# A change to a kernel

A Trainium2 kernel in Tile. Each change is traced through the code before it is run; then its result is given, and at the end why.

## The inputs

From the reference program:

~~~python
D_MODEL = 1024
BATCH = 1
SEQ = 512
DEPTH = 2
HEAD_DIM = 64
SWA_Q_HEADS = 8
SWA_KV_HEADS = 2
SWA_G = SWA_Q_HEADS // SWA_KV_HEADS
DSA_Q_HEADS = 8
DSA_KV_HEADS = 1
DSA_G = DSA_Q_HEADS // DSA_KV_HEADS
IDX_HEADS = 8
IDX_DIM = 32
TOPK_MAX = 256
WINDOW = 128
BLOCK = 128
ROPE_THETA = 10000.0
PLE_DIM = 256
MIX_WIDTH = (SWA_Q_HEADS + DSA_Q_HEADS) * HEAD_DIM
D_FF = -(-(8 * D_MODEL) // (3 * 256)) * 256
DN_ALPHA = (2 * DEPTH) ** 0.25
DN_BETA = (8 * DEPTH) ** -0.25
LN_EPS = 1e-5
NEG = -1e30
IN_SIZES = (SWA_Q_HEADS * HEAD_DIM, SWA_KV_HEADS * HEAD_DIM, SWA_KV_HEADS * HEAD_DIM,
            DSA_Q_HEADS * HEAD_DIM, DSA_KV_HEADS * HEAD_DIM, DSA_KV_HEADS * HEAD_DIM,
            IDX_HEADS * IDX_DIM, IDX_DIM, IDX_HEADS)
IN_COLS = sum(IN_SIZES)
kernel_name = "hymba_swa_sink_dsa_deepnorm_ple"
_drawn_inputs = setup_inputs
def setup_inputs(seed: int = 0) -> dict:
    key = jax.random.key(seed)
    ks = jax.random.split(key, 20)
    nrm = lambda k, shape, scale: jax.random.normal(k, shape, jnp.float32) * scale
    L = DEPTH
    offs = jax.random.randint(ks[2], (BATCH, 1), 0, 1024)
    positions = (offs + jnp.arange(SEQ)[None, :]).astype(jnp.int32)
    return {
        "x": nrm(ks[0], (BATCH, SEQ, D_MODEL), 1.0),
        "p": nrm(ks[1], (DEPTH, BATCH, SEQ, PLE_DIM), 1.0),
        "positions": positions,
        "ln_in_g": 1.0 + nrm(ks[3], (D_MODEL,), 0.02),
        "ln_in_b": nrm(ks[4], (D_MODEL,), 0.02),
        "w_in": nrm(ks[5], (L, D_MODEL, IN_COLS), D_MODEL ** -0.5),
        "attn_sinks": nrm(ks[6], (L, SWA_Q_HEADS), 0.5),
        "idx_k_g": 1.0 + nrm(ks[7], (L, IDX_DIM), 0.02),
        "idx_k_b": nrm(ks[8], (L, IDX_DIM), 0.02),
        "w_o": nrm(ks[9], (L, MIX_WIDTH, D_MODEL), DN_BETA * MIX_WIDTH ** -0.5),
        "ln1_g": 1.0 + nrm(ks[10], (L, D_MODEL), 0.02),
        "ln1_b": nrm(ks[11], (L, D_MODEL), 0.02),
        "w_gu": nrm(ks[12], (L, D_MODEL, 2 * D_FF), D_MODEL ** -0.5),
        "w_down": nrm(ks[13], (L, D_FF, D_MODEL), DN_BETA * D_FF ** -0.5),
        "w_pg": nrm(ks[14], (L, D_MODEL, D_MODEL), D_MODEL ** -0.5),
        "w_pp": nrm(ks[15], (L, PLE_DIM, D_MODEL), DN_BETA * PLE_DIM ** -0.5),
        "ln2_g": 1.0 + nrm(ks[16], (L, D_MODEL), 0.02),
        "ln2_b": nrm(ks[17], (L, D_MODEL), 0.02),
    }
def setup_inputs(seed=0):
    import zlib
    import numpy as np
    out = dict(_drawn_inputs(seed))
    spreads = {}
    factors = {'ln_in_g': 2.79, 'attn_sinks': 22.689, 'idx_k_g': 8.0, 'idx_k_b': 8.0, 'ln_in_b': 2.898}
    for name, (base, spread) in spreads.items():
        noise = np.random.default_rng([zlib.crc32(name.encode()), seed]).standard_normal(out[name].shape)
        drawn = base * np.exp(spread * noise) if base else spread * noise
        out[name] = __import__('jax').numpy.asarray(drawn.astype(out[name].dtype))
    for name, factor in factors.items():
        out[name] = (out[name] * factor).astype(out[name].dtype)
    return out
~~~

## The kernel

This version passes the check below. Parts that the changes do not touch are left out, as marked.

~~~python
import math
from contextlib import ExitStack, nullcontext
import numpy as np
import concourse.bass as bass
import concourse.tile as tile
from concourse import mybir
from concourse._compat import with_exitstack
F32 = mybir.dt.float32
F32R = mybir.dt.float32r
BF16 = mybir.dt.bfloat16
I32 = mybir.dt.int32
AF = mybir.ActivationFunctionType
OP = mybir.AluOpType
L = 2
S = 512
D = 1024
NT = S // 128
KT = D // 128
HD = 64
NH = 8
IH = 8
ID = 32
TOPK = 128
FF = 2816
PD = 256
EPS = 1e-5
ALPHA = (2 * L) ** 0.25
NEG = -1e30
TAKEN = -3e38
THETA = 10000.0
QA, KA, QB, KB, QI, NIN = 0, 512, 768, 1280, 1408, 1704
NSLOT, NTMP = 28, 12
D_GI, D_KI, D_K, D_Q, AHEAD = 9.0, 13.0, 8.0, 18.0, 2
IDX_PACE, NSTART, R_MAIN, R_TOP = 1.5, 2, 0.75, 0.001
LAG = dict(a=1, b=2)
QS = [("a", 0), ("a", 1), ("b", 0), ("b", 1)]
class Order:
    def __init__(self):
        self.now = 0.0
        self.held = []
    def later(self, delay, fn):
        self.held.append((self.now + delay, fn))
    def tick(self, cost):
        self.now += cost
        while self.held and self.held[0][0] <= self.now:
            self.held.pop(0)[1]()
    def flush(self):
        while self.held:
            self.held.pop(0)[1]()
    def run(self, *streams, credit=True):
        live = [[0.0, n, g, r] for n, (g, r) in enumerate(streams)]
        waited = set()
        while live:
            live.sort(key=lambda e: e[:2])
            for e in live:
                try:
                    c = next(e[2])
                except StopIteration:
                    live.remove(e)
                    break
                if c is None:
                    waited.add(e[1])
                else:
                    c, pace = c if isinstance(c, tuple) else (c, c)
                    if e[1] in waited and not credit:
                        e[0] = max([e[0]] + [o[0] for o in live if o[1] not in waited])
                    waited.discard(e[1])
                    e[0] += pace / e[3]
                    self.tick(c)
                    break
            else:
                assert self.held, "every stream waits"
                self.held.pop(0)[1]()
@with_exitstack
def hybrid_kernel(ctx: ExitStack, tc: tile.TileContext, x, p, positions, ln_in_g, ln_in_b, w_in,
                  attn_sinks, idx_k_g, idx_k_b, w_o, ln1_g, ln1_b, w_gu, w_down, w_pg, w_pp,
                  ln2_g, ln2_b, inv_freq, out):
    nc = tc.nc
    PE, V, A, G, SP = nc.tensor, nc.vector, nc.scalar, nc.gpsimd, nc.sync
    const = ctx.enter_context(tc.tile_pool(name="const", bufs=1))
    wst = ctx.enter_context(tc.tile_pool(name="wst", bufs=3))
    wsp = ctx.enter_context(tc.tile_pool(name="wsp", bufs=5))
    slots = ctx.enter_context(tc.tile_pool(name="slots", bufs=NSLOT))
    tmp = ctx.enter_context(tc.tile_pool(name="tmp", bufs=NTMP))
    small = ctx.enter_context(tc.tile_pool(name="small", bufs=4))
    psum = ctx.enter_context(tc.tile_pool(name="psum", bufs=1, space=bass.MemoryType.PSUM))
    order = Order()
    def bank(tag, bufs, dt=F32):
        return psum.tile([128, 512], dt, name="bank", tag="bank", bufs=8)
    def acc():
        return bank("acc", 4)
    def slot(dt=F32R):
        return slots.tile([128, 512], dt, name="slot", tag="slot")
    def t2k(dt=F32):
        return tmp.tile([128, 512], dt, name="t2k", tag="t2k")
    def sm(n, name):
        return small.tile([128, n], F32, name=name, tag=name)
    def bcast_row(dst, src_ap, off, n):
        return SP.dma_start(dst, bass.AP(tensor=src_ap.tensor, offset=src_ap.offset + off, ap=[[0, 128], [1, n]]))
    posi = const.tile([128, NT], I32, name="posi")
    invf = const.tile([128, 48], F32, name="invf")
    posf = const.tile([128, NT], F32, name="posf")
    sink = const.tile([128, L, NH], F32, name="sink")
    nsink = const.tile([128, L, NH], F32, name="nsink")
    ikg = const.tile([128, L, ID], F32, name="ikg")
    ikb = const.tile([128, L, ID], F32, name="ikb")
    fh = const.tile([128, KT, S], F32R, name="fh")
    fl = const.tile([128, KT, S], F32R, name="fl")
    xt = []
    for t in range(NT):
        xt.append(const.tile([128, D], F32, name=f"x{t}"))
    idf = const.tile([128, 128], F32, name="idf")
    idr = const.tile([128, 128], F32R, name="idr")
    def load_x(t):
        for c in (slice(0, 512), slice(512, D)) if t == 0 else (slice(0, D),):
            SP.dma_start(xt[t][:, c], x[0, t * 128:(t + 1) * 128, c])
    gb4 = t2k()
    for i, row in enumerate((ln_in_g, ln_in_b)):
        SP.dma_start(gb4[2 * i:2 * i + 2], bass.AP(tensor=row.tensor, offset=row.offset, ap=[[512, 2], [1, 512]]))
    load_x(0)
    A.dma_start(posi, bass.AP(tensor=positions.tensor, offset=positions.offset, ap=[[1, 128], [128, NT]]))
    A.dma_start(invf, bass.AP(tensor=inv_freq.tensor, offset=inv_freq.offset, ap=[[0, 128], [1, 48]]))
    gb = {}
    def load_gb(key, g_ap, b_ap, off):
        g_t = const.tile([128, D], F32, name="lng", tag="lng")
        b_t = const.tile([128, D], F32, name="lnb", tag="lnb")
        for dst, src in ((g_t, g_ap), (b_t, b_ap)):
            tc.keep_in_program_order(bcast_row(dst, src, off, D))
        gb[key] = (g_t, b_t)
    wq = []
    def plan(a, *cols, extra=False):
        wq.append((a, cols, extra))
    def rows(w, k, a, c0, c1):
        return w[k * 128:(k + a) * 128, c0:c1]
    def plan_down(w, f):
        wq.append(("raw", w, f))
        for name in ("11", "t1", "21", "t2", "22", "t3", "t4"):
            wq.append(("op", name, name == "t4"))
    GROUPS = ((0, 1), (2, 3), (4, 5), (6, 7), (8, 9), (10,))
    for l in range(L):
        for k, a in ((0, 3), (3, 3), (6, 2)):
            plan(a, rows(w_in[l], k, a, QI, NIN))
        for c in (QA, QA + 256, KA, QB, QB + 256):
            if c == KA:
                for k in range(0, KT, 2):
                    plan(2, rows(w_in[l], k, 2, KA, KA + 256), rows(w_in[l], k, 2, KB, KB + 128))
                continue
            for k in range(0, KT, 4):
                plan(4, rows(w_in[l], k, 4, c, c + 256), extra="halves")
        for k0 in (0, 4):
            for h in range(2):
                for k in range(k0, k0 + 4, 2):
                    plan(2, rows(w_o[l], k, 2, h * 512, (h + 1) * 512))
        for fs in GROUPS:
            for f in fs:
                for c in (f * 256, FF + f * 256):
                    for k in range(0, KT, 4):
                        plan(4, rows(w_gu[l], k, 4, c, c + 256))
            if len(fs) == 2:
                plan_down(w_down[l], fs[0])
            else:
                for h in range(2):
                    plan(2, rows(w_down[l], 2 * fs[0], 2, h * 512, (h + 1) * 512))
        for h in range(2):
            for k in range(0, KT, 2):
                plan(2, rows(w_pg[l], k, 2, h * 512, (h + 1) * 512), extra=h == 1)
            plan(2, rows(w_pp[l], 0, 2, h * 512, (h + 1) * 512), extra=h == 1)
    wst_live, w_live = {}, {}
    W_AHEAD, ST_AHEAD = 5, 3
    X_AT = {1: 1, 3: 2, 4: 3}
    wpos = dict(dma=0, split=0, use=0, room=W_AHEAD)
    quarter = {}
    def w_dma(i):
        if wq[i][0] == "op":
            return
        if wq[i][0] == "raw":
            _, w, f = wq[i]
            for q in ("11", "12", "21", "22"):
                h = int(q[1]) - 1
                quarter[q] = [slot(F32) for _ in range(2)]
                for j in range(2):
                    r = (2 * (f + j) + int(q[0]) - 1) * 128
                    SP.dma_start(quarter[q][j], w[r:r + 128, h * 512:(h + 1) * 512])
            return
        a, cols, _ = wq[i]
        n = sum(ap.shape[1] for ap in cols)
        st = wst.tile([128, 1024], F32, name="wst", tag="wst")
        sv = st[:, :a * n].rearrange("p (a n) -> p a n", a=a)
        o = 0
        for ap in cols:
            SP.dma_start(sv[:, :, o:o + ap.shape[1]], ap.rearrange("(a p) n -> p a n", p=128))
            o += ap.shape[1]
        wst_live[i] = st
        if i in X_AT:
            load_x(X_AT[i])
    def w_split(i):
        if wq[i][0] == "raw":
            return
        if wq[i][0] == "op":
            src = quarter[wq[i][1]]
            wpos["room"] -= 1
            w = wsp.tile([128, 2, 1024], F32R, name="wsp", tag="wsp")
            w = w.rearrange("p s (a n) -> p s a n", a=2)
            for j in range(2):
                A.copy(w[:, 0, j], src[j])
                G.tensor_tensor(w[:, 1, j], src[j], w[:, 0, j], OP.subtract)
            if wq[i][1] == "11":
                quarter["t4"] = src
            if wq[i][1] == "t1":
                with tc.issue_after(quarter["after"]):
# ... lines 211 to 216 left out
        st = wst_live.pop(i)
        if extra is True:
            w = [[slot()[:, :n] for _ in range(a)] for _ in range(2)]
            for k in range(a):
                A.copy(w[0][k], st[:, k * n:(k + 1) * n])
                V.tensor_tensor(w[1][k], st[:, k * n:(k + 1) * n], w[0][k], OP.subtract)
            w_live[i] = w
        elif extra == "halves":
            wpos["room"] -= 1
            w = wsp.tile([128, 2, 1024], F32R, name="wsp", tag="wsp")
            src = st.rearrange("p (m h i) -> p m h i", m=16, h=2)
            dst = [w[:, r].rearrange("p (h m i) -> p m h i", h=2, m=16) for r in range(2)]
            A.copy(dst[0], src)
            G.tensor_tensor(dst[1], src, dst[0], OP.subtract)
            w_live[i] = [[[w[:, r, h * 512 + k * 128:h * 512 + (k + 1) * 128] for h in range(2)]
                          for k in range(a)] for r in range(2)]
        else:
            wpos["room"] -= 1
            w = wsp.tile([128, 2, 1024], F32R, name="wsp", tag="wsp")
            A.copy(w[:, 0, :a * n], st[:, :a * n])
            G.tensor_tensor(w[:, 1, :a * n], st[:, :a * n], w[:, 0, :a * n], OP.subtract)
            w = w[:, :, :a * n].rearrange("p s (a n) -> p s a n", a=a)
            w_live[i] = [[w[:, r, k] for k in range(a)] for r in range(2)]
    def w_sums(after):
        q = quarter
        q["after"] = after
        q["t1"], q["t2"] = ([t2k() for _ in range(2)] for _ in range(2))
        with tc.issue_after(after):
            for j in range(2):
                V.tensor_tensor(q["t1"][j], q["12"][j], q["11"][j], OP.subtract)
                V.tensor_tensor(q["t2"][j], q["22"][j], q["t1"][j], OP.subtract)
                V.tensor_tensor(q["12"][j], q["22"][j], q["12"][j], OP.subtract)
        q["t3"] = q["12"]
    def w_pump():
        while True:
            go = False
            staged = sum(e[0] != "op" for e in wq[wpos["split"]:wpos["dma"]])
            if wpos["dma"] < len(wq) and staged < ST_AHEAD:
                w_dma(wpos["dma"])
                wpos["dma"] += 1
                go = True
            i = wpos["split"]
            if i < wpos["dma"] and (wpos["room"] or wq[i][0] == "raw" or wq[i][2] is True and wq[i][0] != "op"):
                w_split(i)
                wpos["split"] += 1
                go = True
            if not go:
                return
    def w_take():
        i = wpos["use"]
        if wq[i][0] == "raw":
            i += 1
        wpos["use"] = i + 1
        assert i in w_live, (i, wpos)
        return w_live.pop(i)
    def w_rel():
        wpos["room"] += 1
        w_pump()
    def mm3(o, sh, sl, mh, ml, start, stop, again=False):
        PE.matmul(o, sh, mh, start=start, stop=False, skip_group_check=again)
        PE.matmul(o, sh, ml, start=False, stop=False, skip_group_check=again)
        PE.matmul(o, sl, mh, start=False, stop=stop, skip_group_check=again)
    jp = const.tile([128, 128], I32, name="jp")
    G.iota(jp, pattern=[[1, 128]], base=0, channel_multiplier=-1)
    V.tensor_scalar(idf, jp, 0.0, None, op0=OP.is_equal)
    V.tensor_copy(idr, idf)
    causal = const.tile([128, S], F32, name="causal")
    G.memset(causal[:, :S - 128], 0.0)
    V.tensor_scalar(causal[:, S - 128:], jp, 0.0, NEG, op0=OP.is_gt, op1=OP.mult)
    win = const.tile([128, 256], F32, name="win")
# ... lines 287 to 289 left out
    for i in range(4):
        ps = bank("gb", 4)
        PE.matmul(ps, idf[:4, i, None].to_broadcast([4, 128]), gb4[:4], start=True, stop=True)
        gb_in.append(ps)
    def tok(t):
        return slice(t * 128, (t + 1) * 128)
    def rstd_of(var, n=1, of=1):
# ... lines 297 to 302 left out
        for _ in range(3):
# ... lines 304 to 309 left out
    def ln_stats(t, h):
        if h == 0:
            stats[t] = small.tile([128, 2, 6], F32, name="bst", tag="bst")
        V.bn_stats(stats[t][:, h, :], xt[t][:, h * 512:(h + 1) * 512])
    def squares(t, nm):
        var = sm(1, "lnvar")
        last["squares"] = A.activation(t2k().bitcast(BF16), xt[t], AF.Square, bias=nm, accum_out=var).ins
        return var
    def ln_in_sums(t):
        total, mean = sm(1, "lnsum1"), sm(1, "lnm")
        A.activation(t2k().bitcast(BF16), xt[t], AF.Copy, accum_out=total)
        A.mul(mean, total, -1.0 / D)
        stats[t] = mean, squares(t, mean)
# ... lines 323 to 358 left out
    def behind(ins, fn):
        def f(*args):
            with tc.issue_after(ins):
                fn(*args)
        return f
    def to_features(t):
        ts = slice(t * 128, (t + 1) * 128)
        for j in range(KT // 4):
            ps = bank("tp", 2)
            for i in range(4):
                k = 4 * j + i
                PE.transpose(ps[:, i * 128:(i + 1) * 128], xt[t][:, k * 128:(k + 1) * 128], idf)
            pv = ps.rearrange("p (a n) -> p a n", a=4)
            last["copy"] = A.copy(fh[:, 4 * j:4 * j + 4, ts], pv).ins
            V.tensor_tensor(fl[:, 4 * j:4 * j + 4, ts], pv, fh[:, 4 * j:4 * j + 4, ts], OP.subtract)
    G.tensor_copy(posf, posi)
    tab64 = const.tile([128, NT, 2, 64], F32, name="tab64")
    tab32 = const.tile([128, NT, 2, 32], F32, name="tab32")
    def split_bits(v, bits):
        e = math.floor(math.log2(abs(v)))
        q = 2.0 ** (e - bits + 1)
        return math.floor(v / q) * q
    def rotary():
# ... lines 382 to 387 left out
        for period, bits, terms in ((2 * math.pi * 4096, 7, 6), (2 * math.pi, 11, 4)):
# ... lines 389 to 400 left out
            if bits == 7:
                yield
            for pr in products:
                G.tensor_tensor(ang[:, :n], pr, ang[:, :n], OP.add)
# ... lines 405 to 410 left out
        G.tensor_scalar(kk[:, :n], kk[:, :n], -2.0, 1.0, op0=OP.mult, op1=OP.add)
        s3 = aa[:, :n].rearrange("p (t f) -> p t f", t=NT)
        c3 = kk[:, :n].rearrange("p (t f) -> p t f", t=NT)
        for tab, f0, h in ((tab64, 0, 32), (tab32, 32, 16)):
            A.copy(tab[:, :, 0, :h], c3[:, :, f0:f0 + h])
            A.copy(tab[:, :, 0, h:], c3[:, :, f0:f0 + h])
            A.copy(tab[:, :, 1, :h], s3[:, :, f0:f0 + h])
            G.tensor_scalar(tab[:, :, 1, h:], s3[:, :, f0:f0 + h], -1.0, 1.0, op0=OP.mult, op1=OP.mult)
    w_pump()
# ... lines 420 to 425 left out
    bcast_row(sink.rearrange("p a b -> p (a b)"), attn_sinks, 0, L * NH)
    def rope(src, t, n, d, hi, lo, dup, each=False, top=None):
        h = d // 2
        tab = tab64 if d == 64 else tab32
        tab = tab[:, t:t + n] if each else tab[:, t, None].to_broadcast([128, n, 2, d])
        t12 = t2k()[:, :2 * n * d].rearrange("p (n c d) -> p n c d", n=n, c=2)
        V.tensor_tensor(t12, src[:, :, None].to_broadcast([128, n, 2, d]), tab, OP.mult)
        t1, t2 = t12[:, :, 0], t12[:, :, 1]
        G.tensor_tensor(t1.rearrange("p n (u i) -> p n u i", u=2), t1.rearrange("p n (u i) -> p n u i", u=2),
                        t2.rearrange("p n (u i) -> p n u i", u=2)[:, :, ::-1], OP.add)
        s = t1 if dup == 1 else t1[:, :, None, :].to_broadcast([128, n, dup, d])
        (top or A.copy)(hi, s)
        G.tensor_tensor(lo, s, hi, OP.subtract)
    def turn(dst, src, n):
        ps = bank("tp", 2, F32R)
        for i in range(n):
            PE.transpose(ps[:, i * 128:(i + 1) * 128], src[:, i * 128:(i + 1) * 128], idr)
        A.copy(dst, ps[:, :n * 128])
    ALL = ((0, 1), (2, 3))
    TAIL = ((0,), (1,), (2,), (3,))
    def from_f(t, k):
        return fh[:, k, tok(t)], fl[:, k, tok(t)]
    def take(n):
        return [w_take() for _ in range(n)]
    def project(ws, n, blocks, lhs, done, rel=0):
        ks = [(i, r, len(w[0])) for i, w in enumerate(ws) for r in range(len(w[0]))]
        ps = [acc() for _ in blocks]
        for k, (i, r, a) in enumerate(ks):
            for o, t in zip(ps, blocks):
                mm3(o[:, :n], *lhs(t, k), ws[i][0][r], ws[i][1][r], k == 0, k == len(ks) - 1)
            if i < rel and r == a - 1:
                w_rel()
            yield 3 * len(blocks) * 0.218 * n / 512
        for o, t in zip(ps, blocks):
            done(t, o)
    for l in range(L):
        kT = {(c, s): slot() for c in range(3) for s in range(2)}
        kiT = slot()
        qiT, qT, work, wi, vt, ma = {}, {}, {}, {}, {}, {}
        ready = set()
        kin, kmv, turned, wide = {}, {}, [], []
        def gi_out(t, ps):
# ... lines 468 to 477 left out
            if t > 0:
                wi[t] = small.tile([128, IH], F32, name="wi", tag="wi", bufs=4)
                V.tensor_scalar(wi[t], ps[:, 288:296], IH ** -0.5 * ID ** -0.5, None, op0=OP.mult)
                qs = [slot(), slot()]
                r1 = ps[:, :256].rearrange("p (n d) -> p n d", n=IH)
                for j in range(2):
                    qv = qs[j].rearrange("p (n u s d) -> p n u s d", n=4, u=2, s=2)
                    rope(r1[:, 4 * j:4 * j + 4], t, 4, ID, qv[:, :, :, 0], qv[:, :, :, 1], 2, top=G.tensor_copy)
            if u == 1:
# ... lines 487 to 489 left out
                for i in range(2):
                    V.scalar_tensor_tensor(kn[:, i], kn[:, i], rs[:, i:i + 1], ikb[:, l], op0=OP.mult, op1=OP.add)
                ks = slot()
                iv = ks[:, :256].rearrange("p (t s u d) -> p t s u d", t=2, s=2, u=2)
                rope(kn, t0, 2, ID, iv[:, :, 0], iv[:, :, 1], 2, each=True, top=G.tensor_copy)
            def turns():
                if u == 1:
                    turn(kiT[:, t0 * 128:(t + 1) * 128], ks, 2)
                    ready.add(("ki", t0))
                for j, q in enumerate(qs):
                    qiT[t, j] = slot()
                    turn(qiT[t, j], q, 4)
                ready.add(("i", t))
                order.tick(0.6)
            order.later(D_GI if t < NT - 1 else D_KI, turns)
        def kv_out(t, ps):
            vt[t] = slot(F32)
            kss = []
            for c0, n, o in ((0, 2, 0), (2, 1, 256)):
                ks = slot()
                kv = ks[:, :n * 256].rearrange("p (n s u d) -> p n s u d", n=n, s=2, u=2)
                rope(ps[:, o:o + n * 64].rearrange("p (n d) -> p n d", n=n), t, n, HD, kv[:, :, 0], kv[:, :, 1], 2)
                A.copy(vt[t][:, c0 * 64:(c0 + n) * 64], ps[:, o + n * 64:o + 2 * n * 64])
                kss.append((c0, n, ks))
            def turns():
                for c0, n, ks in kss:
                    pt = bank("tp", 2, F32R)
                    for i in range(2 * n):
                        PE.transpose(pt[:, i * 128:(i + 1) * 128], ks[:, i * 128:(i + 1) * 128], idr)
                    for i in range(2 * n):
                        A.copy(kT[c0 + i // 2, i % 2][:, tok(t)], pt[:, i * 128:(i + 1) * 128])
                ready.add(("k", t))
                order.tick(0.4)
            order.later(D_K, turns)
        def wide_tables():
            for i in range(2):
                wide.append(t2k())
                A.copy(wide[i].rearrange("p (t n i) -> p t n i", t=NT, n=4),
                       tab64[:, :, i, None, :32].to_broadcast([128, NT, 4, 32]))
        def turned_tables():
            cs = const.tile([128, D], F32, name="lng", tag="lng")
            for i in range(2):
                ps = bank("tp", 2)
                for t in range(NT):
                    PE.transpose(ps[:, tok(t)], wide[i][:, tok(t)], idf)
                A.copy(cs[:, i * 512:(i + 1) * 512], ps)
            return cs[:, :512], cs[:, 512:]
        def q_out(kind, g, ps):
            cos, sin = turned
            m = [t2k() for _ in range(4)]
            for i, (u, tab) in enumerate(((0, cos), (1, sin), (1, cos), (0, sin))):
                V.tensor_tensor(m[i], ps[u], tab, OP.mult)
            qf, qh = ([slot(dt) for _ in range(4)] for dt in (F32, F32R))
            for u, op in ((0, OP.subtract), (1, OP.add)):
                o, hi = m[2 * u:2 * u + 2]
                G.tensor_tensor(o, o, hi, op)
                A.copy(hi.bitcast(F32R), o)
                G.tensor_tensor(o, o, hi, OP.subtract)
                for r, src in enumerate((hi, o)):
                    d = slice(r * 64 + u * 32, r * 64 + u * 32 + 32)
                    for j in range(4):
                        SP.dma_start(qf[j][d], src[j * 32:(j + 1) * 32])
            for j in range(4):
                A.copy(qh[j], qf[j])
            qT[kind, g] = qh
            def landed():
                for t in range(NT):
                    ready.add((kind, t, g))
            order.later(D_Q, landed)
        def wait(*keys):
            while not all(k in ready for k in keys):
                yield None
        def index():
            for t in range(1, NT):
                yield from wait(("i", t), *[("ki", b) for b in range(0, t + 1, 2)])
                nk = (t + 1) * 128
                work[t] = const.tile([128, nk], F32, name=f"work{t}", tag=f"work{t}")
                for h in range(IH):
                    ps = bank("sc", 2)
                    PE.matmul(ps[:, :nk], qiT[t, h // 4][:, (h % 4) * 128:(h % 4 + 1) * 128], kiT[:, :nk],
                              start=True, stop=True)
                    A.activation(ps[:, :nk], ps[:, :nk], AF.Relu)
                    V.scalar_tensor_tensor(work[t], ps[:, :nk], wi[t][:, h:h + 1],
                                           causal[:, S - nk:] if h == 0 else work[t], op0=OP.mult, op1=OP.add)
                    yield 0.22 * nk / 512, IDX_PACE
                ready.add(("w", t))
        def topk():
            for t in range(1, NT):
                yield from wait(("w", t))
                w = work[t]
                for _ in range(TOPK // 8):
                    m8 = sm(8, "m8")
                    V.max(m8, w)
                    V.match_replace(w, m8, w, TAKEN)
                    yield 1e-3
                V.tensor_scalar(w, w, TAKEN / 2, NEG, op0=OP.is_gt, op1=OP.mult)
                ready.add(("s", t))
        def scores(kind, t, g, st):
            if kind == "a":
                k0, nk, c = max(0, t - 1) * 128, (256 if t else 128), g
                mask = win if t else win[:, 128:]
                yield from wait((kind, t, g), *[("k", b) for b in range(max(2, t + 1))])
            else:
                k0, nk, c = 0, (t + 1) * 128, 2
                yield from wait((kind, t, g), *[("k", b) for b in range(max(2, t + 1))], *[("s", t)] * (t > 0))
                mask = work[t] if t else causal[:, S - 128:]
            nn = max(nk, 256)
            per = 512 // nn
            ng, sums = sm(4, "ng"), sm(4, "sums")
            es = []
            for j in range(4):
                if j % per == 0:
                    ps, e = bank("sc", 2), t2k()
                o = j % per * nn
                for s in range(2):
                    PE.matmul(ps[:, o:o + nn], qT[kind, g][j][:, tok(t)], kT[c, s][:, k0:k0 + nn],
                              start=(s == 0), stop=(s == 1))
                es.append(e[:, o:o + nk])
                far = nsink[:, l, 4 * g + j:4 * g + j + 1] if kind == "a" else 3e38
                V.tensor_tensor_reduce(es[j], ps[:, o:o + nk], mask, -HD ** -0.5, far, op0=OP.add, op1=OP.min,
                                       accum_out=ng[:, j:j + 1])
                yield 0.44 * nn / 512
            for j in range(4):
                A.activation(es[j], es[j], AF.Exp, bias=ng[:, j:j + 1], scale=-1.0, accum_out=sums[:, j:j + 1])
            if kind == "a":
                ek = sm(4, "ek")
                G.tensor_tensor(ek, sink[:, l, 4 * g:4 * g + 4], ng, OP.add)
                A.activation(ek, ek, AF.Exp)
                G.tensor_tensor(sums, sums, ek, OP.add)
            V.reciprocal(sums, sums)
            st.extend([es, sums, k0 // 128, nk // 128])
        def values(kind, t, g, st):
            es, sums, b0, nb = st
            c = g if kind == "a" else 2
            rb = small.tile([128, 256], F32, name="rb", tag="rb", bufs=3)
            G.tensor_copy(rb.rearrange("p (j d) -> p j d", j=4), sums[:, :, None].to_broadcast([128, 4, 64]))
            both = acc()
            o = both[:, :256].rearrange("p (a n) -> p a n", a=2)
            st.extend([both, rb])
            pts = {}
            lag, cost = LAG[kind], 0.45
            if kind == "b":
                yield from wait("x read")
            def pv(b):
                for u in range(2):
                    PE.matmul(o[u * 64:(u + 1) * 64], vt[b0 + b][:, c * 64:(c + 1) * 64], pts[b][:, u],
                              start=b == 0, stop=b == nb - 1)
            for b in range(nb):
                ps = bank("tp", 2)
                for j in range(4):
                    PE.transpose(ps[:, j * 128:(j + 1) * 128], es[j][:, b * 128:(b + 1) * 128], idf)
                pt = t2k()
                A.copy(pt, ps)
                pts[b] = pt.rearrange("p (a u n) -> p u a n", a=2, u=2)
                yield 0.44
                if b >= lag:
                    pv(b - lag)
                    yield cost
            for b in range(max(0, nb - lag), nb):
                pv(b)
                yield cost
        def scaled(kind, t, g, st):
            both, rb = st[-2:]
            o, pr = (both[:, i * 256:(i + 1) * 256].rearrange("p (a n) -> p a n", a=2) for i in range(2))
            yield 0.0
            for a in range(2):
                PE.transpose(pr[:, a], rb[:, a * 128:(a + 1) * 128], idf)
            tt = t2k()
            rr, of = (tt[:, i * 256:(i + 1) * 256].rearrange("p (a n) -> p a n", a=2) for i in range(2))
            A.copy(rr, pr)
            yield 0.22
            V.tensor_tensor(of, o, rr, OP.mult)
            if kind == "a":
                m = ma[t, g] = slot().rearrange("p (s a n) -> p s a n", s=2, a=2)
                hi, lo = m[:, 0], m[:, 1]
            else:
                k = 4 + 2 * g
                hi, lo = fh[:, k:k + 2, tok(t)], fl[:, k:k + 2, tok(t)]
            A.copy(hi, of)
            G.tensor_tensor(lo, of, hi, OP.subtract)
            ready.add(("m" + kind, t, g))
        units = [(kind, t, g) for kind in "ab" for t in range(NT) for g in range(2)]
        def attention():
            st = {}
            for i in range(len(units) + AHEAD + 1):
                gs = []
                if i < len(units):
                    st[i] = []
                    gs.append(scores(*units[i], st[i]))
                if AHEAD <= i < len(units) + AHEAD:
                    gs.append(values(*units[i - AHEAD], st[i - AHEAD]))
                if i > AHEAD:
                    gs.append(scaled(*units[i - AHEAD - 1], st.pop(i - AHEAD - 1)))
                while gs:
                    none = True
                    for g in list(gs):
                        try:
                            c = next(g)
                        except StopIteration:
                            gs.remove(g)
                            none = False
                            continue
                        if c is not None:
                            none = False
                            yield c
                    if none:
                        yield None
        def res_out(h, scale, norm=None, stat=False):
            c = slice(h * 512, (h + 1) * 512)
            def f(t, ps):
                if stat:
                    if h == 0:
                        stats[t] = sm(2, "lnsum")
                    V.tensor_tensor_reduce(xt[t][:, c], ps, xt[t][:, c], 1.0, 0.0, op0=OP.add, op1=OP.add,
                                           accum_out=stats[t][:, h:h + 1])
                elif scale is None:
                    V.tensor_tensor(xt[t][:, c], ps, xt[t][:, c], OP.add)
                else:
                    V.scalar_tensor_tensor(xt[t][:, c], xt[t][:, c], scale, ps, op0=OP.mult, op1=OP.add)
                if norm is not None:
                    ln_sums(t, stats.pop(t), norm)
            return f
        def from_ma(t, k):
            m = ma[t, k // 2]
            return m[:, 0, k % 2], m[:, 1, k % 2]
        def queries(kind, g):
            ps = [acc(), acc()]
            for k in range(KT):
                if k % 4 == 0:
                    w = w_take()
                for u in range(2):
                    mm3(ps[u], w[0][k % 4][u], w[1][k % 4][u], fh[:, k], fl[:, k], k == 0, k == KT - 1)
                if k % 4 == 3:
                    w_rel()
                yield 6 * 0.227
            q_out(kind, g, ps)
        def start():
            ws = take(3)
            for t in range(NT):
                if l == 0 or t == 3:
                    to_features(t)
                    yield 0.9
                if l == 0 and t == 0:
                    with tc.issue_after(last["copy"]):
                        ln_in_sums(2)
                    ln_in_sums(3)
                    for _ in table:
                        pass
                if l == 0 and t + 1 < NT:
                    ln_in(t + 1)
                done = gi_out
                if l == 0 and t + 1 < NT:
                    done = behind(last["norm"], gi_out)
                if l == 0 and t == 2:
                    with tc.issue_after(last["norm"]):
                        V.tensor_scalar(nsink, sink, -1.0, None, op0=OP.mult)
                yield from project(ws, 296, (t,), from_f, done, 3 * (t == 3))
                if t == 1:
                    wide_tables()
            turned.extend(turned_tables())
            for q in QS[:NSTART]:
                yield from queries(*q)
            ws = take(4)
            for b in ALL:
                yield from project(ws, 384, b, from_f, kv_out, 4 * (b is ALL[-1]))
        def rest():
            for q in QS[NSTART:]:
                yield from queries(*q)
            load_gb(("1", l), ln1_g, ln1_b, l * D)
            ready.add("x read")
            wo = [take(2), take(2)]
            for b in ALL:
                yield from wait(*[("ma", t, g) for t in b for g in range(2)])
                for h in range(2):
                    yield from project(wo[h], 512, b, from_ma, res_out(h, ALPHA), 2 * (b is ALL[-1]))
        order.run((start(), 1.0), (index(), 1.0), credit=False)
        order.run((rest(), R_MAIN), (attention(), 1.0), (topk(), R_TOP))
        order.flush()
        wo = [take(2), take(2)]
        def last_o():
            for b in TAIL:
                for h in range(2):
                    one = project(wo[h], 512, b, lambda t, k: from_f(t, k + 4),
                                  res_out(h, None, ("1", l) if h == 1 else None, True), 2 * (b is TAIL[-1]))
                    for k, c in enumerate(one):
                        yield c
                        if b is TAIL[-1] and k == 1:
                            to_features(h)
        order.run((last_o(), 1.0))
        load_gb(("2", l), ln2_g, ln2_b, l * D)
        def gate_up(first, made):
            ps = {}
            ws = take(4)
            def product(j, f, k, r):
                wh, wl = (ws[2 * j + k // 4][s][k % 4][:, f * 128:(f + 1) * 128] for s in range(2))
                mm3(ps[j, f][:, r], wh, wl, fh[:, k, r], fl[:, k, r], k == 0, k == KT - 1)
            def finish(f):
                a = t2k()
                A.activation(a, ps[0, f], AF.Silu)
                V.tensor_tensor(a, ps[1, f], a, OP.mult)
                made(f, a)
            if first:
                for j in range(2):
                    ps[j, 0], ps[j, 1] = acc(), acc()
                    for k in range(KT):
                        for f in range(2):
                            product(j, f, k, slice(0, 256))
                    to_features(2 + j)
            r = slice(256, 512) if first else slice(0, 512)
            for f in range(2):
                if (0, f) not in ps:
                    ps[0, f] = acc()
            for k in range(KT):
                for f in range(2):
                    product(0, f, k, r)
                if k % 4 == 3:
                    w_rel()
            for f in range(2):
                if (1, f) not in ps:
                    ps[1, f] = acc()
                for k in range(KT):
                    product(1, f, k, r)
                    if f == 1 and k % 4 == 3:
                        w_rel()
                finish(f)
        def parts(src, pair=None):
            h = pair or [slot()[:, :src.shape[1]] for _ in range(2)]
            A.copy(h[0], src)
            end = V.tensor_tensor(h[1], src, h[0], OP.subtract)
            return h, end.ins
        def factors(r):
            lo, hi = slice(0, 256), slice(256, 512)
            def made(f, a):
                r[f] = a
                if f == 0:
                    a11 = slot()
                    r["11"], _ = parts(a[:, lo], [a11[:, lo], a11[:, hi]])
                    r["q"] = t2k()
# ... lines 828 to 830 left out
                q1, q2 = t2k(), r.pop("q")
                s12 = [slot(), slot()]
                V.tensor_tensor(q1[:, lo], e[:, hi], o[:, hi], OP.add)
                r["s1"], _ = parts(q1[:, lo], [p[:, lo] for p in s12])
# ... lines 835 to 838 left out
                s34, r["end"] = parts(q2)
                for name, src, c in (("12", odd, lo), ("22", odd, hi), ("s3", s34, lo), ("s4", s34, hi)):
                    r[name] = [p[:, c] for p in src]
            return made
        def down(hs, first):
            seen = set()
            def add(half, h, ps):
                for u in range(2):
                    t = 2 * half + u
                    res_out(h, ALPHA if first and (t, h) not in seen else None)(t, ps[u])
                    seen.add((t, h))
            def product(left, w, ps, fs, new, stop):
                for u in range(2):
                    c = slice(u * 128, (u + 1) * 128)
                    for f in fs:
                        sh, sl = hs[f][left]
                        mm3(ps[u], sh[:, c], sl[:, c], w[0][f], w[1][f], new and f == 0, stop and f == 1, True)
            pa, pc, pb = ([acc(), acc()] for _ in range(3))
            three = tuple(zip(("11", "s1", "12"), take(3), (pa, pc, pb), ((0, 0), (1, 1), (0, 0))))
            for f in range(2):
                for left, w, ps, out in three:
                    product(left, w, ps, (f,), True, True)
                    if f == 1:
                        w_rel()
                        add(*out, ps)
            for left, ps, out in (("s2", pa, (0, 1)), ("s4", pc, (0, 1)), ("s3", pa, (1, 1)), ("22", pa, (1, 0))):
                w = w_take()
                product(left, w, ps, (0, 1), False, True)
                w_rel()
                add(*out, ps)
        for gi, fs in enumerate(GROUPS):
            hs = []
            for f in fs:
# ... lines 872 to 878 left out
                if gi == 1 and f == fs[0]:
                    pT = {}
                    for k in range(2):
                        ps = bank("tp", 2)
                        for t in range(NT):
                            o = t % 2 * 256 + k * 128
                            PE.transpose(ps[:, tok(t)], pin[t // 2][:, o:o + 128], idf)
                        pT[k] = [slot(), slot()]
                        A.copy(pT[k][0], ps)
                        V.tensor_tensor(pT[k][1], ps, pT[k][0], OP.subtract)
            if gi == 0:
                pin = [slot(F32), slot(F32)]
                for i in range(2):
                    SP.dma_start(pin[i].rearrange("p (t n) -> p t n", t=2),
                                 p[l, 0, i * 256:(i + 1) * 256].rearrange("(t p) n -> p t n", p=128))
            if len(fs) == 2:
                down(hs, gi == 0)
                continue
            for h in range(2):
                ps = [acc() for _ in range(NT)]
# ... lines 899 to 945 left out
_INS = ["x", "p", "positions", "ln_in_g", "ln_in_b", "w_in", "attn_sinks", "idx_k_g", "idx_k_b", "w_o",
        "ln1_g", "ln1_b", "w_gu", "w_down", "w_pg", "w_pp", "ln2_g", "ln2_b"]
def kernel(**inputs):
# ... lines 949 to 955 left out
    for name, a in ins + [("inv_freq", inv)]:
        arrays[f"in_{name}_dram"] = a
        args.append(nc.dram_tensor(f"in_{name}_dram", a.shape, mybir.dt.from_np(a.dtype), kind="ExternalInput").ap())
    o = nc.dram_tensor("out_0_dram", (1, S, D), F32, kind="ExternalOutput").ap()
# ... lines 960 to 964 left out
~~~

## The check

Each version is built for the chip and then run in the instruction-level simulator with its race detector on. The run must end, and the outputs must be finite and agree with the reference within bounds. A version can fail by a data race, a semaphore race, a deadlock, NaN or inf, wrong values, a read of memory that it has not written, or a refusal by the build. The simulator fills memory that was never written with NaN and refuses most reads of bytes that still belong to an earlier tile. Tile gives a tile its slot at its first write; tiles of one tag take their slots in the order in which the code first writes them, while other ready work may be reordered; a deadlock over slots is found when the kernel is built.

## Change 1, to the kernel above

~~~diff
--- before.py
+++ after.py
@@ -30,7 +30,7 @@
 THETA = 10000.0
 QA, KA, QB, KB, QI, NIN = 0, 512, 768, 1280, 1408, 1704
 NSLOT, NTMP = 28, 12
-D_GI, D_KI, D_K, D_Q, AHEAD = 9.0, 13.0, 8.0, 18.0, 2
+D_GI, D_KI, D_K, D_Q, AHEAD = 9.0, 13.0, 8.0, 14.0, 2
 IDX_PACE, NSTART, R_MAIN, R_TOP = 1.5, 2, 0.75, 0.001
 LAG = dict(a=1, b=2)
 QS = [("a", 0), ("a", 1), ("b", 0), ("b", 1)]
@@ -83,6 +83,7 @@
     slots = ctx.enter_context(tc.tile_pool(name="slots", bufs=NSLOT))
     tmp = ctx.enter_context(tc.tile_pool(name="tmp", bufs=NTMP))
     small = ctx.enter_context(tc.tile_pool(name="small", bufs=4))
+    dram = ctx.enter_context(tc.tile_pool(name="dram", bufs=1, space=bass.MemoryType.DRAM))
     psum = ctx.enter_context(tc.tile_pool(name="psum", bufs=1, space=bass.MemoryType.PSUM))
     order = Order()
     def bank(tag, bufs, dt=F32):
@@ -140,11 +141,9 @@
     for l in range(L):
         for k, a in ((0, 3), (3, 3), (6, 2)):
             plan(a, rows(w_in[l], k, a, QI, NIN))
-        for c in (QA, QA + 256, KA, QB, QB + 256):
-            if c == KA:
-                for k in range(0, KT, 2):
-                    plan(2, rows(w_in[l], k, 2, KA, KA + 256), rows(w_in[l], k, 2, KB, KB + 128))
-                continue
+        for k in range(0, KT, 2):
+            plan(2, rows(w_in[l], k, 2, KA, KA + 256), rows(w_in[l], k, 2, KB, KB + 128))
+        for c in (QA, QA + 256, QB, QB + 256):
             for k in range(0, KT, 4):
                 plan(4, rows(w_in[l], k, 4, c, c + 256), extra="halves")
         for k0 in (0, 4):
@@ -539,19 +538,20 @@
             m = [t2k() for _ in range(4)]
             for i, (u, tab) in enumerate(((0, cos), (1, sin), (1, cos), (0, sin))):
                 V.tensor_tensor(m[i], ps[u], tab, OP.mult)
-            qf, qh = ([slot(dt) for _ in range(4)] for dt in (F32, F32R))
+            qf = wsp.tile([128, 4, 512], F32, name="qf", tag="wsp")
+            kept = dram.tile([4, 4, 32, 512], F32, name="kept", tag="kept", bufs=4)
             for u, op in ((0, OP.subtract), (1, OP.add)):
                 o, hi = m[2 * u:2 * u + 2]
                 G.tensor_tensor(o, o, hi, op)
                 A.copy(hi.bitcast(F32R), o)
                 G.tensor_tensor(o, o, hi, OP.subtract)
                 for r, src in enumerate((hi, o)):
-                    d = slice(r * 64 + u * 32, r * 64 + u * 32 + 32)
-                    for j in range(4):
-                        SP.dma_start(qf[j][d], src[j * 32:(j + 1) * 32])
-            for j in range(4):
-                A.copy(qh[j], qf[j])
-            qT[kind, g] = qh
+                    SP.dma_start(kept[2 * r + u].rearrange("j p n -> (j p) n"), src)
+                    SP.dma_start(qf[(2 * r + u) * 32:(2 * r + u + 1) * 32], kept[2 * r + u].rearrange("j p n -> p j n"))
+            for t in range(NT):
+                qT[kind, t, g] = slot()
+                A.copy(qT[kind, t, g].rearrange("p (j n) -> p j n", j=4), qf[:, :, tok(t)])
+            w_rel()
             def landed():
                 for t in range(NT):
                     ready.add((kind, t, g))
@@ -602,7 +602,7 @@
                     ps, e = bank("sc", 2), t2k()
                 o = j % per * nn
                 for s in range(2):
-                    PE.matmul(ps[:, o:o + nn], qT[kind, g][j][:, tok(t)], kT[c, s][:, k0:k0 + nn],
+                    PE.matmul(ps[:, o:o + nn], qT[kind, t, g][:, j * 128:(j + 1) * 128], kT[c, s][:, k0:k0 + nn],
                               start=(s == 0), stop=(s == 1))
                 es.append(e[:, o:o + nk])
                 far = nsink[:, l, 4 * g + j:4 * g + j + 1] if kind == "a" else 3e38
@@ -719,7 +719,7 @@
                     w = w_take()
                 for u in range(2):
                     mm3(ps[u], w[0][k % 4][u], w[1][k % 4][u], fh[:, k], fl[:, k], k == 0, k == KT - 1)
-                if k % 4 == 3:
+                if k == 3:
                     w_rel()
                 yield 6 * 0.227
             q_out(kind, g, ps)
@@ -746,12 +746,12 @@
                 yield from project(ws, 296, (t,), from_f, done, 3 * (t == 3))
                 if t == 1:
                     wide_tables()
+            ws = take(4)
+            for b in ALL:
+                yield from project(ws, 384, b, from_f, kv_out, 4 * (b is ALL[-1]))
             turned.extend(turned_tables())
             for q in QS[:NSTART]:
                 yield from queries(*q)
-            ws = take(4)
-            for b in ALL:
-                yield from project(ws, 384, b, from_f, kv_out, 4 * (b is ALL[-1]))
         def rest():
             for q in QS[NSTART:]:
                 yield from queries(*q)
~~~

### Trace

1. The hunks, in order.
- `D_Q` 18.0 to 14.0: the delay before `landed` adds `(kind, t, g)` to `ready`.
- New DRAM pool `dram`.
- Weight plan: the four K/V pieces move ahead of QA; QA, QA+256, QB, QB+256 follow as "halves". Tags `wst`, `wsp`.
- `q_out`: `qf` becomes one F32 [128,4,512] tile of tag `wsp`; new DRAM tile `kept` [4,4,32,512], bufs 4; 16 SBUF-to-SBUF DMAs become 4 stores and 4 loads; four `slot()` tiles `qT[kind, t, g]`; one `w_rel()`.
- `scores`: lhsT becomes `qT[kind, t, g][:, j*128:(j+1)*128]`.
- `queries`: `w_rel()` only at k == 3.
- `start`: the K/V projection moves before `turned_tables()` and the queries.

2. Do plan and takes agree? Per layer the plan is 3 index pieces, 4 K/V, 8 halves, then `w_o`. The takes are `take(3)`, `take(4)`, two `w_take()` in each of four `queries`, then `take(2), take(2)`. Same order. `X_AT` fires at entries 1, 3, 4; entries 3 and 4 are still staged pieces, so they reach `load_x`.

3. Is each entry split before it is taken (`assert i in w_live`)? `room` starts at 5. The first `w_pump()` splits entries 0-4, room 0. The project of t == 3 has rel 3 and splits 5, 6, 7. `take(4)` needs 3-6: present. The last K/V project has rel 4 and splits 8-11. Query a0 takes 7 at k=0, releases at k=3 (splits 12), takes 8 at k=4, releases in `q_out` (13). a1 takes 9, 10 and splits 14, 15; b0 takes 11, 12 and splits 16, 17; b1 takes 13, 14 and splits 18 and 19. `wo` then needs 15-18, all split. Each query still releases twice, so the count balances into the next layer.

4. Does `qf` find a `wsp` slot? Size: 4·512·4 = 8192 bytes per partition, equal to 2·1024·4, so the tag does not grow. For a0 at `q_out`, the tag has seen 8, 9, 10, 11, 12: five tiles in five slots, 7 already consumed. `qf` is first written by the load DMA. It needs 8's slot; 8's last readers are the matmuls k=4..7, traced earlier, and they depend only on 8 and `fh`/`fl`. Entry 13 is traced after `qf` and has to wait for a free slot, such as `qf`'s after its four `A.copy` readers. Those need four `slot` tiles. The same pattern holds for a1 (10), b0 (12), b1 (14): `qf` borrows the room of the tile just finished, and the moved `w_rel()` hands it back only afterwards. No sixth tile is ever asked for.

5. Can `slot` supply run out? The old `q_out` took 8 slots (4 `qf`, 4 `qh`); the new one takes 4. In the new order at the end of a1: `kT` 6, `kiT` 1, `vt` 4, `qiT` up to 6, `qT` 8, and unturned `ks`. kv_out(0,1) falls after the first project, 8·6·0.218·0.75 ≈ 7.8 ticks; kv_out(2,3) after another 7.8 plus index ticks. Turns follow D_K = 8 later, so `ks` of 2, 3 are turned during a0's 10.9 ticks, before its `q_out`. The `qs` of t=3 (D_KI = 13) are turned during K/V. At a0's `q_out`: 6+1+4+at most 6+4 = 21; at a1's, 25 in the worst case, fewer as `index` retires `qiT`. During K/V: `kT` 6, `kiT` 1, `vt` 4, `ks` 8, `qiT`/`qs` up to about 8: 27 at the worst, of 28. In `rest`, b0 and b1 add 8, while `qT[a, t, g]` now frees per t as `scores` proceeds and `ma` grows to 8. With `qiT` and `kiT` gone: 6+4+8+8+remaining a tiles; each `ma` is written after its unit's `qT` was read, so a tiles plus `ma` stay near 8, total about 26. The old form held all four `qh` of a group until t=3, so this peak is lower. `gi_out` lines are left out and not counted.

6. Does the `held` queue matter? `tick` pops only the head, and `D_Q` 14 only moves when `scores` may be traced. `qT[kind, t, g]` is set inside `q_out`, before `landed` is queued; the matmul's dependency on the `A.copy` comes from the tile, whatever the delay.

7. `wide` lifetime. The two `wide` `t2k` tiles, written at t == 1, now live through the K/V projects until `turned_tables()`. Two of 12 are held; `rope` takes one `t12` at a time, two per `kv_out`, each released by its own chain. Ten remain, enough. `turned_tables` writes `lng`, read by `q_out` until b1, before `load_gb(("1", l))` in trace order as before; the layer-norm users of `lng` are left out.

8. Data layout. Old: `qf[j]` partitions r·64+u·32.. got `src[j*32:(j+1)*32]`. New: store `kept[2r+u]` as (j p) n, so `kept[i, j, p, n] = src[j*32+p, n]`. Load into partitions (2r+u)·32 = r·64+u·32 with view p j n: `qf[i*32+p, j, n] = src[j*32+p, n]`. Trips: u=0,r=0 i=0, partitions 0-31; u=0,r=1 i=2, 64-95; u=1,r=0 i=1, 32-63; u=1,r=1 i=3, 96-127. All 128 partitions and all four `kept` parts are written before their reads. The copy gives `qT[kind,t,g][:, j*128+n] = qf[:, j, t*128+n]`, the old `qh[j][:, tok(t)]`. The `scores` operand is the same 128×128 block.

9. DMA legality. All are F32 to F32: `hi` is an F32 `t2k` tile, written through a bitcast, and both ends of each DMA are F32, so no cast is asked of SP. The SBUF side keeps partitions in dim 0; the transposed view sits on the DRAM side, which the Trainium skill ("DMA: Bandwidth & Descriptors") names as the correct place for such blocking. Runs are 2048 contiguous bytes, 128 descriptors per DMA. The `A.copy` reads SBUF with a stride of 512 elements inside the 2048-element row and writes F32R, as the old rounding copy did.

10. Is the load from `kept` ordered after the store? Both are issued on SP, and the same skill page says one queue does not order a DMA after the write of an earlier one. The order comes from `kept = dram.tile(...)`: it is a pool tile, so Tile records the store and makes the load wait on its completion. Each of the four pieces touches a disjoint `kept[i]`.

11. Neighbours on SP and ACT. The loads wait in SP's queue on G's subtracts and on a `wsp` slot freed by earlier matmuls; weight DMAs behind them are delayed, and none of them feeds those matmuls. On ACT the four copies precede entry 13's split copy in the code: the right order.

12. Weighing. No certain fault was found. The riskiest new access is the load `kept[2 * r + u].rearrange("j p n -> p j n")` right behind its store on SP, closed by `kept` being a Tile pool tile. Next is a slot deadlock: `wsp` runs with zero spare, closed by moving `w_rel()` behind the copies, and `slot` peaks near 27 of 28 on an estimate. The forecast is a pass.

Verdict before the run: it passes the check (chance of passing: 70 in 100).

### Result

The version passed the check. It also gave the right result on a Trainium2 chip.

## Why change 1 passed

A near version deadlocked:

~~~text
DeadlockException: Deadlock detected!
Tile wst_2413 (needed by I-2414, InstDMACopy from kernel.py::190) is waiting for a slot of tag 'wst' (without tag= or offset=, a tile's tag is its name) of pool 'wst' (bufs=3); all of that tag's slots are held by wst_1298, wst_1782, wst_1854.
Tile qf_1870 (needed by I-1876, InstDMACopy from kernel.py::551) is waiting for a slot of tag 'wsp' of pool 'wsp' (bufs=5); all of that tag's slots are held by wsp_1137, wsp_1245, wsp_1295, wsp_1779, wsp_1851.
If the tiles on a line above must be live at the same time, raise bufs= for their tag or give some of them another tag.
  line 961, in kernel: with tile.TileContext(nc, schedule_with_timeline_sim=True) as tc:
~~~

From that version to this one:

~~~diff
--- before.py
+++ after.py
@@ -539,5 +539,4 @@
             for i, (u, tab) in enumerate(((0, cos), (1, sin), (1, cos), (0, sin))):
                 V.tensor_tensor(m[i], ps[u], tab, OP.mult)
-            wpos["room"] -= 1
             qf = wsp.tile([128, 4, 512], F32, name="qf", tag="wsp")
             kept = dram.tile([4, 4, 32, 512], F32, name="kept", tag="kept", bufs=4)
@@ -721,5 +720,5 @@
                 for u in range(2):
                     mm3(ps[u], w[0][k % 4][u], w[1][k % 4][u], fh[:, k], fl[:, k], k == 0, k == KT - 1)
-                if k % 4 == 3:
+                if k == 3:
                     w_rel()
                 yield 6 * 0.227
~~~

The weak point is the tag `wsp` (`bufs=5`). The change puts `qf` there, while the counter `room` lets `w_pump` keep five weight tiles outstanding. The deciding rule comes from the code and the check: tiles of one tag are first written in code order, and each needs a free slot at that write.

In the near version `queries` still released at `k % 4 == 3`. The release at k == 7 ran `w_pump` before `q_out`, so a fifth unread weight tile was written ahead of `qf`. The later `wpos["room"] -= 1` came too late. The message shows it: qf_1870 waits on `wsp`, held by wsp_1137, wsp_1245, wsp_1295, wsp_1779 and wsp_1851, five weight tiles, since only `w_split` names a tile `wsp`. By the count of step 3, the matmuls that read them are all traced after `qf`. wst_2413 waits on three staged tiles whose splits queue behind `qf`. The build found this, so no program existed.

The passing version releases only at `if k == 3:`. At `q_out` four unread weights are live, and the tile read at k = 4..7 frees its slot for `qf`. The `w_rel()` after the four `A.copy` reads returns that room.

The trace in hindsight. The forecast was right. Step 4 decided it: `qf` takes the slot of the weight tile just read, and the moved `w_rel()` returns it afterwards. Step 3's entry numbers recount correctly.

Step 5 says "at most 6+4 = 21" at a0's `q_out`. That rightly leaves out `ks`: kv_out(2,3) comes just before a0, its turns are due 8 ticks later, and a0 lasts 10.9, so they are turned; the sum 21 holds. Its K/V figure counts "`ks` 8" although blocks 0 and 1 turn 8 ticks later, a bound rather than a count.

Steps 5 and 7 rested on left-out `gi_out` and layer-norm lines. The pass settles the `slot` supply and the `kept` ordering for this build.

To carry over. When a change puts a new tile under a pool tag whose slots a prefetch counter already fills, count the unread tiles of that tag at the new tile's first write, in code order. The release that would prefetch into that slot should come after the new tile's first write (here after its last reader), not before its allocation; else raise `bufs=` or give the new tile another tag.
